# A change to a kernel

A Trainium2 kernel in raw Bass. Each change is traced through the code before it is run; then its result is given, and at the end why.

## The inputs

From the reference program:

~~~python
D_MODEL = 2048
BATCH = 1
SEQ = 256
DEPTH = 1
N_META = 16
GRID_W = 64
ROW_WIN = 8
COL_WIN = 16
NA_HEAD_DIM = 64
NA_WIDTH = D_MODEL // 2
NA_HEADS = NA_WIDTH // NA_HEAD_DIM
SSM_WIDTH = D_MODEL // 2
SSM_GROUP = 16
SSM_GROUPS = SSM_WIDTH // SSM_GROUP
SSM_STATE = 64
DT_MIN = 1e-3
DT_MAX = 1e-1
D_FF = ((8 * D_MODEL // 3 + 255) // 256) * 256
CONV_W = 3
RMS_EPS = 1e-6
IN_SPLITS = [NA_WIDTH, 2 * NA_WIDTH, 3 * NA_WIDTH, 3 * NA_WIDTH + SSM_WIDTH,
             3 * NA_WIDTH + SSM_WIDTH + D_MODEL]
IN_COLS = 3 * NA_WIDTH + SSM_WIDTH + 2 * D_MODEL
kernel_name = "hybrid_natten_s5_convffn_encoder"
_drawn_inputs = setup_inputs
def setup_inputs(seed: int = 0) -> dict:
    key = jax.random.key(seed)
    ks = jax.random.split(key, 24)
    f32 = jnp.float32
    G, N, C = SSM_GROUPS, SSM_STATE, SSM_GROUP
    def nrm(k, shape, scale):
        return jax.random.normal(k, shape, f32) * scale
    n_idx = jnp.arange(N, dtype=f32)
    lam_re = -0.5 + 0.01 * jax.random.normal(ks[5], (DEPTH, 2, G, N), f32)
    lam_im = math.pi * n_idx + 0.01 * jax.random.normal(ks[6], (DEPTH, 2, G, N), f32)
    log_step = jax.random.uniform(ks[7], (DEPTH, 2, G), f32, math.log(DT_MIN), math.log(DT_MAX))
    b_scale = (2.0 * C) ** -0.5
    c_scale = (2.0 * N) ** -0.5
    return {
        "x": nrm(ks[0], (BATCH, SEQ, D_MODEL), 1.0),
        "meta_tokens": nrm(ks[1], (N_META, D_MODEL), 1.0),
        "norm1_g": 1.0 + nrm(ks[2], (DEPTH, D_MODEL), 0.02),
        "w_in": nrm(ks[3], (DEPTH, D_MODEL, IN_COLS), D_MODEL ** -0.5),
        "na_rpb": nrm(ks[4], (DEPTH, NA_HEADS, 2 * ROW_WIN - 1, 2 * COL_WIN - 1), 0.02),
        "ssm_lam_re": lam_re,
        "ssm_lam_im": lam_im,
        "ssm_log_step": log_step,
        "ssm_b_re": nrm(ks[8], (DEPTH, 2, G, N, C), b_scale),
        "ssm_b_im": nrm(ks[9], (DEPTH, 2, G, N, C), b_scale),
        "ssm_c_re": nrm(ks[10], (DEPTH, 2, G, C, N), c_scale),
        "ssm_c_im": nrm(ks[11], (DEPTH, 2, G, C, N), c_scale),
        "ssm_d": nrm(ks[12], (DEPTH, SSM_WIDTH), 1.0),
        "w_glu": nrm(ks[13], (DEPTH, SSM_WIDTH, SSM_WIDTH), SSM_WIDTH ** -0.5),
        "w_proj_na": nrm(ks[14], (DEPTH, NA_WIDTH, D_MODEL), NA_WIDTH ** -0.5),
        "w_proj_ssm": nrm(ks[15], (DEPTH, SSM_WIDTH, D_MODEL), SSM_WIDTH ** -0.5),
        "w_out": nrm(ks[16], (DEPTH, D_MODEL, D_MODEL), D_MODEL ** -0.5),
        "norm2_g": 1.0 + nrm(ks[17], (DEPTH, D_MODEL), 0.02),
        "w_up": nrm(ks[18], (DEPTH, D_MODEL, 2 * D_FF), D_MODEL ** -0.5),
        "conv_w": nrm(ks[19], (DEPTH, CONV_W, D_FF), CONV_W ** -0.5),
        "conv_b": nrm(ks[20], (DEPTH, D_FF), 0.01),
        "w_down": nrm(ks[21], (DEPTH, D_FF, D_MODEL), D_FF ** -0.5),
        "final_g": 1.0 + nrm(ks[22], (D_MODEL,), 0.02),
    }
def setup_inputs(seed=0):
    import zlib
    import numpy as np
    out = dict(_drawn_inputs(seed))
    spreads = {}
    factors = {'norm1_g': 8.0,
     'na_rpb': 23.808,
     'ssm_lam_re': 64.0,
     'ssm_lam_im': 27.286,
     'ssm_log_step': 25.911,
     'ssm_b_re': 39.76,
     'ssm_b_im': 39.432,
     'ssm_c_re': 39.392,
     'ssm_c_im': 39.568,
     'norm2_g': 3.647,
     'conv_b': 23.946,
     'final_g': 7.971}
    for name, (base, spread) in spreads.items():
        noise = np.random.default_rng([zlib.crc32(name.encode()), seed]).standard_normal(out[name].shape)
        drawn = base * np.exp(spread * noise) if base else spread * noise
        out[name] = __import__('jax').numpy.asarray(drawn.astype(out[name].dtype))
    for name, factor in factors.items():
        out[name] = (out[name] * factor).astype(out[name].dtype)
    return out
~~~

## The kernel

This version passes the check below. Parts that the changes do not touch are left out, as marked.

~~~python
import math
from contextlib import ExitStack
import numpy as np
import concourse.bass as bass
from concourse import mybir
D_MODEL = 2048
SEQ = 256
N_META = 16
GRID_W = 64
ROW_WIN = 8
COL_WIN = 16
DH = 64
HEADS = (D_MODEL // 2) // DH
HALF = D_MODEL // 2
GROUP = 16
GROUPS = HALF // GROUP
STATE = 64
D_FF = ((8 * D_MODEL // 3 + 255) // 256) * 256
EPS = 1e-6
SEED = 4
DIRS = 2
P = 128
L = N_META + SEQ
LIVE = N_META - 2
NL = L - LIVE
KT = D_MODEL // P
KH = HALF // P
FT = D_FF // P
DEPTH = 4
UNIT = 1024
CB = 256
UKT = UNIT // CB
G_SCAN = 6
G_SSM = 2
G_ATT = 2 * KT // 2 - G_SCAN - G_SSM
# ... lines 36 to 41 stand in the diff
PPU = PAIRS // (4 * G_SSM)
GRID_ROWS = SEQ // GRID_W
# ... lines 44 to 55 left out
def encoder_block(nc, x, meta, norm1_g, w_in, rpb, lam_re, lam_im, log_step, b_re, b_im, c_re, c_im,
                  ssm_d, w_glu, w_proj_na, w_proj_ssm, w_out, norm2_g, w_up, conv_w, conv_b, w_down,
                  final_g, out):
    F = mybir.dt.float32
    R = mybir.dt.float32r
# ... lines 61 to 63 left out
    ds = bass.ds
# ... lines 65 to 71 left out
    with ctx:
        def sem(name):
            return ctx.enter_context(nc.semaphore(name))
        base = (nc.sbuf_base + 31) // 32 * 32
        cursor = [base]
        def keep(name, shape, dt=F):
            t = nc.alloc_sbuf_tensor_at(name, shape, dt, offset=cursor[0])
            cursor[0] += (int(np.prod(shape[1:])) * 4 + 31) // 32 * 32
            return t
# ... lines 81 to 83 left out
        hnh = keep("act_hi", [P, KT, L], R)
        hnl = keep("act_lo", [P, KT, L], R)
        o_tr = cursor[0]
        tr = keep("norm_ring", [P, DEPTH, L])
# ... lines 88 to 93 stand in the diff
        gains = keep("gains", [P, 2 * KT])
# ... lines 95 to 100 stand in the diff
            return nc.alloc_sbuf_tensor_at(name, shape, dt, offset=arena + off)
        xtok = at("x_tokens", 0, [P, 3, D_MODEL])
        X = at("scan_states", 0, [P, NCH + 1, 2 * DIRS, PAIRS])
        gate_ssm = at("gate_ssm", 0, [P, KT, NL])
        ygh = at("gelu_hi", 16512, [P, KH, NL], R)
        ygl = at("gelu_lo", 16512 + 8256, [P, KH, NL], R)
        o_y = 35328
        yT = at("y_ssm", o_y, [P, KH, L])
        x0T = at("x_feature_major", o_y, [P, KT, L])
        braw = at("b_raw", 24576, [P, 2, DIRS * PAIRS, GROUP])
        o_u = o_y + KH * L * 4
        U = at("u_chunks", o_u, [P, PAIRS, NCH])
        stg = at("qkv_stage", o_u + 8704, [P, 2, 2, L])
        vst = at("v_stage", o_u + 8704 + 4352, [P, 3, CB])
# ... lines 115 to 118 left out
        BB = at("b_bar", o_p, [P, DIRS * PAIRS, 3, GROUP])
        CC = at("c_slots", o_p + 12288, [P, DIRS * PAIRS, 3, GROUP])
# ... lines 121 to 123 left out
        o_r = o_p + 32256
        cnat = at("c_rows", o_r, [P, DIRS, KH, 2, STATE])
# ... lines 126 to 134 left out
        t1p = at("t1_p", o_r, [P, 320])
        t2p = at("t2_p", o_r + 1280, [P, 320])
# ... lines 137 to 150 stand in the diff
        vs = at("v_ring", o_a + 4256, [P, 2, 3, P])
        bi = at("bias_ring", o_a + 7328, [P, 4, EWIN, GRID_W])
        S = at("scores", o_a + 13472, [P, 2, 2, L])
# ... lines 154 to 169 left out
        xT = at("xT", o_x, [P, KT, L])
# ... lines 171 to 174 left out
        ps = ctx.enter_context(nc.psum_tensor("ps", [P, 8, 512], F))
        s_x = [sem(f"x_loaded_{h}") for h in range(2)]
        s_gain = sem("gains_loaded")
        s_gtp = sem("gains_transposed")
        s_gcp = sem("gains_copied")
        s_par = sem("params_loaded")
        s_fg = sem("final_gain_loaded")
        s_raw = [sem(f"unit_loaded_{i}") for i in range(DEPTH)]
        s_hi = sem("unit_hi_made")
        s_lo = sem("unit_split")
# ... lines 185 to 197 stand in the diff
        s_xre = sem("xT_reloaded")
        s_rows = sem("rows_ready")
        s_ptp = sem("params_transposed")
        s_pcp = sem("params_copied")
        s_pd = sem("param_step_dve")
# ... lines 203 to 205 left out
        s_u = sem("u_chunks_ready")
        s_kev = sem("qkv_block_copied")
        s_kst = sem("qk_stored")
        s_vtd = sem("v_block_copied")
        s_vtp = sem("v_transposed")
        s_vcp = sem("v_copied")
        s_vst = sem("v_stored")
        s_wd = sem("w_fwd_made")
        s_wp = sem("w_bwd_made")
        s_wtp = sem("w_transposed")
        s_wts = sem("w_copied")
        s_sps = sem("chunk_inputs_summed")
        s_ssb = sem("chunk_inputs_copied")
        s_scan = sem("scan_done")
        s_bz = sem("b_masked_zeroed")
        s_bb = sem("b_masked_filled")
        s_gd = sem("g_fwd_made")
        s_gp = sem("g_bwd_made")
        s_kps = sem("kernel_summed")
        s_tm = sem("toeplitz_copied")
        s_yps = sem("y_summed")
        s_ysb = sem("y_copied")
        s_ysa = sem("y_copied_by_act")
# ... lines 229 to 237 left out
        s_nm = sem("row_max_ready")
# ... lines 239 to 241 left out
        s_ptsb = sem("probs_copied")
        s_pv = sem("pv_summed")
        s_ah = sem("attn_hi_made")
        s_al = sem("attn_lo_made")
# ... lines 246 to 254 left out
        s_g = sem("gates_made")
# ... lines 256 to 260 left out
        s_mx = sem("mix_made")
        s_mh = sem("mix_hi_made")
        s_ml = sem("mix_lo_made")
        s_h1 = sem("h1_block_added")
# ... lines 265 to 267 left out
        s_ge = sem("hidden_gelu_made")
        s_fm = sem("hidden_made")
        s_fh = sem("hidden_hi_made")
        s_fl = sem("hidden_lo_made")
# ... lines 272 to 279 left out
        U_U, U_V, U_K, U_Q, U_G = 0, 16, 32, 48, 64
# ... lines 281 to 286 left out
        ITERS_IN = 2
# ... lines 288 to 352 left out
        def hi_unit(act, base_u, k):
            act.wait_ge(s_raw[k % DEPTH], base_u * 4 + 16 * (k // DEPTH + 1))
            if not (isinstance(base_u, int) and base_u + k < DEPTH):
                act.wait_ge(s_used, base_u + (k - DEPTH + 1))
            act.activation(slot(whi, k), slot(raw, k), ACT.Copy).then_inc(s_hi, 1)
        def lo_unit(pool, base_u, k):
            pool.wait_ge(s_hi, base_u + (k + 1))
            pool.tensor_tensor(slot(wlo, k), slot(raw, k), slot(whi, k).bitcast(F), ALU.subtract).then_inc(s_lo, 1)
        def split_loop(eng, unit, first, iters, per):
# ... lines 362 to 374 stand in the diff
            full = [P, 2, n, GROUP]
            a = t1[:, 0:4 * n * GROUP].rearrange("p (q r n c) -> p q r n c", q=2, r=2, c=GROUP)
# ... lines 377 to 387 left out
        def w_make(eng, pair, sl, d, t1, t2):
            return matrices(eng, Wn, pwW, BB, 1, 0, pair, sl, d, t1, t2)
        def g_make(eng, pair, sl, d, t1, t2):
            return matrices(eng, Gn, pwG, CC, 0, 1, pair, sl, d, t1, t2)
        def y_copy(copy, eng, p, i, k, half, done):
            eng.wait_ge(s_yps, p + (k + 1 + SEED))
            b = k % PB
            for j in range(half * CHUNK // 2, (half + 1) * CHUNK // 2):
                dst = yT[32 * b:32 * b + 32, ds(i + k // PB, 1), :].rearrange("p a (c j) -> p j (a c)", j=CHUNK)[:, j, :]
                last = copy(dst, ps[32 * j:32 * j + 32, 6 + k % 2, 0:NCH])
# ... lines 398 to 404 stand in the diff
            pool.memset(padt[:, :], 0.0)
            pool.drain()
            pool.affine_select(out=ident[:, :], in_=ident[:, :], compare_op=ALU.not_equal, fill=1.0,
                               base=0, pattern=[[-1, P]], channel_multiplier=1).then_inc(s_const, 1)
# ... lines 409 to 416 left out
            for r in range(QROWS):
                m = mask[r * GRID_W:(r + 1) * GRID_W, COL_WIN:GRID_W]
                pool.affine_select(out=m, in_=m, compare_op=ALU.is_ge, fill=MASKED,
# ... lines 420 to 429 stand in the diff
                           rpb[0, :, ROW_WIN - GRID_ROWS:ROW_WIN - GRID_ROWS + DROWS, :]).then_inc(s_pad2, 16)
            split_loop(pool, lo_unit, U_U, ITERS_IN, 8)
            split_loop(pool, lo_unit, U_V, ITERS_IN - 1, 8)
            def w_bwd(p, k):
# ... lines 434 to 444 stand in the diff
                lo_unit(pool, U_K - 8 + DEPTH, k)
            with pool.Fori(0, ITERS_IN - 1) as i:
# ... lines 447 to 485 left out
            split_loop(pool, lo_unit, U_PROJ, 4, 8)
            split_loop(pool, lo_unit, U_OUT, 4, 8)
            split_loop(pool, lo_unit, U_UP, FT // 4, 16)
# ... lines 489 to 525 stand in the diff
            act.dma_start(drow[:, :], ssm_d[0].rearrange("(q c) -> q c", q=PAIRS)).then_inc(s_par, 16)
            for n in range(3):
# ... lines 528 to 555 stand in the diff
            act.wait_ge(s_pcp, 2)
# ... lines 557 to 559 left out
            act.activation(v(9), v(7), ACT.Sin, scale=0.5).then_inc(s_pa, 1)
            for d in range(DIRS):
                for q in range(2):
                    n = 2 * d + q
                    act.wait_ge(s_ctp, n + 1)
                    for h in range(2):
                        hs = slice(64 * h, 64 * h + 64)
                        for sl, part, sign in ((0, 0, 1.0), (1, 1, -1.0), (2, 0, -1.0)):
                            src = ps[64 * part:64 * part + 64, 4 + n, :].rearrange("p (q g c) -> p q g c", g=2, c=GROUP)
                            last = act.activation(CC[hs, d * PAIRS + 16 * q:d * PAIRS + 16 * (q + 1), sl, :],
                                                  src[:, :, h, :], ACT.Copy, scale=sign)
                    last.then_inc(s_ccp, 1)
            def v_copy(i, k, start):
                act.wait_ge(s_vtp, 2 * i + (k + 1 + SEED))
# ... lines 574 to 583 stand in the diff
                              vst[:, 0:2, :]).then_inc(s_vst, 16)
                act.dma_start(v_d[2 * P:L, ds(col, CB)], vst[0:N_META, 2, :]).then_inc(s_vst, 16)
# ... lines 586 to 605 left out
            def wt_copy(p, k):
                act.wait_ge(s_wtp, p + (k + 1 + SEED))
                act.wait_ge(s_sps, p + (k - 1 + SEED))
                act.activation(WT[:, k % 2, :, :].rearrange("p a b -> p (a b)"), ps[:, 4 + k % 2, :], ACT.Copy)\
                   .then_inc(s_wts, 1)
            def k_blocks(i, start):
                for k in range(8):
                    wt_copy(16 * i, 2 * k)
# ... lines 614 to 620 stand in the diff
                        store_block(i, k // 4, L, 0, k_d, km, N_META)
            k_blocks(0, True)
            with act.Fori(1, ITERS_IN) as i:
                k_blocks(i, False)
            with act.Fori(0, ITERS_IN) as i:
# ... lines 626 to 644 stand in the diff
                    src = BB[hs, :, 1:3, :].rearrange("p (d q) r c -> p d q r c", d=DIRS)[:, :, ds(p + k, 1), :, :]
                    last = act.activation(Bm[hs, k % GSLOTS, :, :, GROUP * h:GROUP * (h + 1)],
                                          src.rearrange("p d q r c -> p d (q r) c"), ACT.Copy)
                last.then_inc(s_bb, 1)
            act.wait_ge(s_bz, 1)
# ... lines 650 to 662 left out
            def tm_block(i, last):
                for k in range(4):
                    for n in range(PPU * k, PPU * (k + 1), 2):
                        for pair in (n, n + 1):
                            tm_copy(4 * PPU * i, pair)
                            if not (last and pair >= 4 * PPU - GSLOTS):
                                b_copy(4 * PPU * i, pair + GSLOTS)
# ... lines 670 to 676 stand in the diff
            def att_load(b, j):
# ... lines 678 to 681 left out
                act.dma_start(vs[0:N_META, j, 2, :], v_d[2 * P:L, ds(b * P, P)]).then_inc(s_qkv[j], 16)
# ... lines 683 to 704 left out
            def att_iteration(i, start, last):
                for k in range(4):
# ... lines 707 to 710 left out
                    if k % 2 == 0 and (k or not start):
                        att_hi(i, k // 2 - 1)
# ... lines 713 to 720 stand in the diff
            act.wait_ge(s_vst, 16 * 8)
            act.wait_ge(s_ysb, PAIRS + SEED)
# ... lines 723 to 764 left out
            for i in range(4):
                for k in range(2):
                    for n in range(4):
                        hi_unit(act, (U_OUT + DEPTH) + 8 * i, 4 * k + n)
                    act.wait_ge(s_h1, 2 * i + (k + 1 + SEED))
                    for m in range(2):
                        tile = 4 * i + (2 * k + m)
                        act.activation(hnh[:, ds(tile, 1), 0:NL].rearrange("p k n -> p (k n)"),
                                       xT[:, ds(tile, 1), LIVE:L].rearrange("p k n -> p (k n)"), ACT.Copy,
# ... lines 774 to 780 stand in the diff
                for k in range(2):
# ... lines 782 to 805 left out
            for n in range(KT // 2):
                act.wait_ge(s_ot, n + 1)
                act.activation(sqt[:, n % 2, :], ps[:, n, :], ACT.Square, accum_out=fin[:, 0, n:n + 1]).then_inc(s_sum, 1)
                act.drain()
            act.wait_ge(s_var, 3)
            act.activation(fin[:, 1, 4:6], fin[:, 1, 2:4], ACT.Sqrt).then_inc(s_sd, 1)
            act.wait_ge(s_rs, 1)
# ... lines 813 to 840 stand in the diff
            dve.wait_ge(s_ptp, 1)
# ... lines 842 to 936 left out
            dve.nop().then_inc(s_pd, 1)
# ... lines 938 to 944 stand in the diff
                dst = X[:, 1:NCH + 1, :, ds(p + k, 1)].rearrange("p c r q -> p (r q) c")
                src = ps[:, 6 + k % 2, 0:4 * NCH].rearrange("p (r c) -> p r c", c=NCH)
                dve.tensor_copy(dst[:, 0:2, :], src[:, 0:2, :])
                dve.tensor_copy(dst[:, 2:4, :], src[:, 2:4, ::-1]).then_inc(s_ssb, 1)
            dve.wait_ge(s_bz, 1)
            w_fwd(0, 0)
            w_fwd(0, 2)
            def in_block(i, last):
                for k in range(0, 8, 2):
                    s_copy(8 * i, k)
                    s_copy(8 * i, k + 1)
                    if not (last and k >= 8 - WSLOTS):
# ... lines 957 to 966 stand in the diff
            parts = ps[:, 4, 2 * half:4 * half].rearrange("p (o d r q) -> p d o r q", o=2, d=DIRS, r=2)
            def scan_step(c):
                here = X[:, c, :, :].rearrange("p r q -> p (r q)").unsqueeze(1).to_broadcast([P, 2, half])
                after = X[:, c + 1, :, :].rearrange("p (d r) q -> p d r q", d=DIRS)
                dve.tensor_tensor(prod, here, step, ALU.mult)
                for r in range(2):
                    dve.drain()
                    dve.tensor_tensor(after, after, parts[:, :, :, r, :], ALU.add)
                dve.drain()
# ... lines 976 to 991 stand in the diff
            dve.tensor_scalar(smf, ps[0:2, 2:4, 0:P], SCALE, None, ALU.mult)
# ... lines 993 to 1004 left out
            def out_block(i, last):
                for k in range(0, 4 * PPU, 2):
                    for n in (k, k + 1):
                        y_copy(dve.tensor_copy, dve, 4 * PPU * i, 4 * PPU // PB * i, n, 0, s_ysb)
                    if not (last and k >= 4 * PPU - GSLOTS):
# ... lines 1010 to 1019 stand in the diff
                dve.wait_ge(s_ptps, 4 * i + (k - 1 + SEED))
# ... lines 1021 to 1044 left out
            def att_iteration(i, start):
                for k in range(4):
                    att_scores(i, k)
                    if start and k == 0:
                        dve.wait_ge(s_ysa, PAIRS + SEED)
                        dve.wait_ge(s_ygh, 1)
                        dve.tensor_tensor(ygl[:, :, :], yT[:, :, LIVE:L], ygh[:, :, :].bitcast(F), ALU.subtract).then_inc(s_ygl, 1)
# ... lines 1052 to 1057 stand in the diff
            att_lo(HEADS // 4 - 1, 1)
            dve.wait_ge(s_m8, 1)
            dve.tensor_tensor(anl[:, :, 0:2], ps[:, 3, 0:2 * KH].rearrange("p (b t) -> p b t", t=2),
                              anh[:, :, 0:2].bitcast(F), ALU.subtract).then_inc(s_mal, 1)
# ... lines 1062 to 1162 left out
        def _(pe):
# ... lines 1164 to 1166 left out
            def half_unit(base_u, k, q, units, m, xh, xl, lo, n, bank):
                if m == 0:
                    pe.wait_ge(s_lo, base_u + (k + 1))
                for t in range(UKT):
                    kt = q * UKT + t
                    cols = slice(t * CB + m * P, t * CB + (m + 1) * P)
                    o = ps[:, bank, 0:n]
                    low = xl[kt // KH][:, kt % KH, lo:lo + n] if isinstance(xl, tuple) else xl[:, kt, lo:lo + n]
                    mm(o, slot(whi, k)[:, cols], xh[:, kt, lo:lo + n], start=kt == 0, stop=False)
                    mm(o, slot(whi, k)[:, cols], low, start=False, stop=False)
                    ins = mm(o, slot(wlo, k)[:, cols], xh[:, kt, lo:lo + n], start=False, stop=kt == units * UKT - 1)
                if m == 1:
                    ins.then_inc(s_used, 1)
            def product(base_u, k0, units, xh, xl, lo, n, banks, split_before=None, split=s_nl):
                for q in range(units):
                    if split_before is not None:
# ... lines 1183 to 1213 stand in the diff
            for n in range(2):
                nc.tensor.transpose(ps[:, 7, 48 + 88 * n:48 + 88 * (n + 1)], crow[:, n, :], ident[0:88, 0:88])
# ... lines 1216 to 1407 left out
            with pe.Fori(0, 4) as i:
                for k in range(2):
                    pe.wait_ge(s_mx, 4 * i + (2 * k - 2 + SEED))
                    product(U_PROJ + 8 * i, 4 * k, 2, anh, anl, 0, NL, (4 * k, 4 * k + 1))
                    pe.wait_ge(s_zl, KH)
                    product(U_PROJ + 8 * i, 4 * k + 2, 2, zh, zl, 0, NL, (4 * k + 2, 4 * k + 3))
            def out_blocks(i, start):
                for k in range(2):
                    pe.wait_ge(s_h1, 2 * i + (k - 1 + SEED))
# ... lines 1417 to 1428 stand in the diff
                    pe.wait_ge(s_fm, 4 * i + (2 * k - 2 + SEED))
                    product(U_UP + 16 * i, 8 * k, 4, hnh, hnl, 0, NL, (4 * k, 4 * k + 1), KT + SEED)
                    product(U_UP + 16 * i, 8 * k + 4, 4, hnh, hnl, 2, SEQ, (4 * k + 2, 4 * k + 3))
            def down(base_u, kt, k, first, final):
                pe.wait_ge(s_lo, base_u + (k + 1))
# ... lines 1434 to 1462 left out
def kernel(**inputs):
# ... lines 1464 to 1469 left out
    for name in _INS:
        a = _np.ascontiguousarray(inputs[name])
        arrays[f"in_{name}"] = a
        args.append(nc.dram_tensor(f"in_{name}", a.shape, _mybir.dt.from_np(a.dtype), kind="ExternalInput").ap())
    args.append(nc.dram_tensor("out_h", (1, SEQ, D_MODEL), _mybir.dt.float32, kind="ExternalOutput").ap())
# ... lines 1475 to 1477 left out
~~~

## The check

Each version is built for the chip and then run in the instruction-level simulator with its race detector on. The run must end, and the outputs must be finite and agree with the reference within bounds. A version can fail by a data race, a semaphore race, a deadlock, NaN or inf, wrong values, a read of memory that it has not written, or a refusal by the build. The simulator fills memory that was never written with NaN and refuses most reads of bytes that still belong to an earlier tile.

## Change 1, to the kernel above

~~~diff
--- before.py
+++ after.py
@@ -36,6 +36,7 @@
 CHUNK = 4
 NCH = L // CHUNK
 PAIRS = GROUPS // 2
+SCAN_STEPS = 9
 WSLOTS = 4
 GSLOTS = 4
 PB = P // (2 * GROUP)
@@ -88,6 +89,8 @@
         vm = nc.alloc_sbuf_tensor_at("v_meta", [N_META, KH, P], F, offset=o_tr)
         o_sq = cursor[0]
         sq = keep("square_ring", [P, 2, L])
+        dg = nc.alloc_sbuf_tensor_at("scale_diagonals", [P, 3, P], F, offset=o_sq)
+        sqj = nc.alloc_sbuf_tensor_at("token_squares_out", [P, HALF], F, offset=o_tr)
         rstd = keep("rstd", [P, L])
         ident = keep("ident", [P, P])
         ones = keep("ones", [P, P])
@@ -95,6 +98,7 @@
         cvw = keep("conv_params", [P, 4 * FT])
         mask = keep("col_mask", [P, GRID_W])
         stat = keep("att_stats", [P, 4, 2, 2])
+        tst = keep("token_stats", [P, 3, 4])
         arena = (cursor[0] + 31) // 32 * 32
         def at(name, off, shape, dt=F):
             assert off % 32 == 0 and arena + off + int(np.prod(shape[1:])) * 4 <= nc.sbuf_usable_end, (name, off)
@@ -137,14 +141,15 @@
         Tm = at("toeplitz", o_r + 2560, [P, 2, P])
         Bm = at("b_masked", o_r + 3584, [P, GSLOTS, DIRS, 2, 2 * GROUP])
         o_g = o_r + 6656
-        Wn = at("w_nat", o_g, [P, WSLOTS, DIRS, 2, P])
+        Wn = at("w_nat", o_y, [P, WSLOTS, DIRS, 2, P])
         WT = at("w_tr", o_g + 8192, [P, 2, 2 * DIRS, P])
         pwW = at("pow_in", o_r + 21088, [P, DIRS * PAIRS, 2, CHUNK])
         gate_na = at("gate_na", o_g, [P, KT, NL])
         t1v = nc.alloc_sbuf_tensor_at("t1_v", [P, 320], F, offset=o_sq)
-        t2v = nc.alloc_sbuf_tensor_at("t2_v", [P, 320], F, offset=o_sq + 1280)
-        qm = nc.alloc_sbuf_tensor_at("q_meta", [P, KH, 2], F, offset=o_sq + 2560)
-        km = nc.alloc_sbuf_tensor_at("k_meta", [P, KH, N_META], F, offset=o_sq + 2624)
+        t2w = at("t2_w", o_g, [P, 256])
+        t2v = at("t2_v", o_r + 21088, [P, 320])
+        qm = nc.alloc_sbuf_tensor_at("q_meta", [P, KH, 2], F, offset=o_sq + 1280)
+        km = nc.alloc_sbuf_tensor_at("k_meta", [P, KH, N_META], F, offset=o_sq + 1344)
         o_a = o_p
         qs = at("q_ring", o_a, [P, 2, NL])
         ks = at("k_ring", o_a + 2080, [P, 2, L])
@@ -185,13 +190,16 @@
         s_used = sem("unit_consumed")
         s_const = sem("constants_made")
         s_xtp = sem("x_transposed")
+        s_tsq = sem("token_squares_made")
+        s_dg = sem("scale_diagonals_made")
+        s_rb = sem("scale_spread")
+        s_sc = sem("block_scaled")
         s_xt = sem("xT_copied")
         s_sq = sem("squares_made")
         s_ss = sem("squares_summed")
         s_sq_used = sem("square_tile_summed")
         s_var = sem("variance_made")
         s_sd = sem("deviation_made")
-        s_nt = sem("norm_tile_made")
         s_nh = sem("norm_hi_made")
         s_nl = sem("norm_lo_made")
         s_spill = sem("xT_spilled")
@@ -362,13 +370,6 @@
             with eng.Fori(0, iters) as i:
                 for k in range(per):
                     unit(eng, (first + DEPTH) + per * i, k)
-        def norm_lo(pool, which, n):
-            with pool.Fori(0, KT // DEPTH) as i:
-                for k in range(DEPTH):
-                    pool.wait_ge(s_nh, DEPTH * i + (KT * which + k + 1))
-                    pool.tensor_tensor(hnl[:, ds(DEPTH * i + k, 1), 0:n].rearrange("p k n -> p (k n)"), tr[:, k, 0:n],
-                                       hnh[:, ds(DEPTH * i + k, 1), 0:n].rearrange("p k n -> p (k n)").bitcast(F),
-                                       ALU.subtract).then_inc(s_nl, 1)
         def matrices(eng, dst, powers, tab, first, second, pair, sl, d, t1, t2):
             n = powers.shape[3]
             dq = ds(pair + d * PAIRS, 2)
@@ -398,7 +399,6 @@
             last.then_inc(done, 1)
         @block.gpsimd
         def _(pool):
-            pool.sem_inc(s_nl, SEED)
             pool.memset(ones[:, :], 1.0).then_inc(s_const, 1)
             pool.memset(ident[:, :], 0.0)
             pool.memset(mask[:, :], 0.0)
@@ -420,10 +420,8 @@
                                    base=COL_WIN // 2 - 1 - COL_WIN, pattern=[[-1, far]], channel_multiplier=1)
                 pool.drain()
             pool.drain()
-            for k in range(DEPTH - 1):
+            for k in range(DEPTH):
                 lo_unit(pool, 0, k)
-            norm_lo(pool, 0, L)
-            lo_unit(pool, 0, DEPTH - 1)
             pool.dma_start(pad_d, padt[:, 0:PADW]).then_inc(s_pad1, 16)
             pool.wait_ge(s_pad1, 16)
             pool.dma_start(pad_d[:, GRID_W - COL_WIN:GRID_W - COL_WIN + RPB_COLS].rearrange("(h d) c -> h d c", h=HEADS),
@@ -434,11 +432,12 @@
                 pool.wait_ge(s_wtp, p + (k - WSLOTS + 2 + SEED))
                 w_make(pool, p + k, k % WSLOTS, 1, t1p, t2p).then_inc(s_wp, 2)
                 pool.drain()
-            pool.wait_ge(s_pd, 1)
+            pool.wait_ge(s_spill, 16)
+            pool.memset(Wn[:, :, :, :, :], 0.0)
             pool.wait_ge(s_ccp, 4)
-            pool.memset(Wn[:, :, :, :, :], 0.0)
             pool.memset(Bm[:, :, :, :, :], 0.0).then_inc(s_bz, 1)
             pool.drain()
+            pool.wait_ge(s_pd, 1)
             for k in range(8):
                 if k in (3, 5):
                     w_bwd(0, k - 3)
@@ -489,37 +488,10 @@
             split_loop(pool, lo_unit, U_DOWN, FT // 2 - 1, 4)
         @block.scalar
         def _(act):
-            for seeded in (s_ptsb, s_g, s_ge, s_u, s_kev, s_vtd, s_vcp, s_wts, s_tm, s_ysa):
+            for seeded in (s_ptsb, s_ge, s_kev, s_vtd, s_vcp, s_wts, s_tm, s_ysa):
                 act.sem_inc(seeded, SEED)
             for n, g in enumerate((norm1_g[0], norm2_g[0])):
                 act.dma_start(grow[n * KT:(n + 1) * KT, :], g.rearrange("(k p) -> k p", p=P)).then_inc(s_gain, 16)
-            def squares(src, tile, t, ring, k, lo, n):
-                act.wait_ge(s_sq_used, t + (SEED - ring.shape[1]))
-                act.activation(ring[:, k, 0:n], src[:, ds(tile, 1), lo:lo + n].rearrange("p k n -> p (k n)"),
-                               ACT.Square).then_inc(s_sq, 1)
-            def norm_root(which, n):
-                act.wait_ge(s_var, which + 1)
-                act.activation(rstd[:, 0:n], rstd[:, 0:n], ACT.Sqrt).then_inc(s_sd, 1)
-            def norm_hi(which, n):
-                with act.Fori(0, KT // DEPTH) as i:
-                    for k in range(DEPTH):
-                        act.wait_ge(s_nt, DEPTH * i + (KT * which + k + 1))
-                        act.activation(hnh[:, ds(DEPTH * i + k, 1), 0:n].rearrange("p k n -> p (k n)"),
-                                       tr[:, k, 0:n], ACT.Copy).then_inc(s_nh, 1)
-            def root_table():
-                act.drain()
-                act.activation(stat[:, 0, 0, 0:1], ones[:, 0:1], ACT.Sqrt)
-            act.wait_ge(s_const, 1)
-            root_table()
-            with act.Fori(0, KT // DEPTH) as i:
-                for k in range(DEPTH):
-                    act.wait_ge(s_xt, DEPTH * i + (k + 1))
-                    squares(x0T, DEPTH * i + k, DEPTH * i + (k + 1), tr, k, 0, L)
-            for k in range(DEPTH - 1):
-                hi_unit(act, 0, k)
-            norm_root(0, L)
-            norm_hi(0, L)
-            hi_unit(act, 0, DEPTH - 1)
             act.dma_start(rows[:, 0, :], lam_re[0].rearrange("d (q g) n -> (d q) (g n)", g=2)).then_inc(s_par, 16)
             act.dma_start(rows[:, 1, :], lam_im[0].rearrange("d (q g) n -> (d q) (g n)", g=2)).then_inc(s_par, 16)
             act.dma_start(lst[:, 0:2], log_step[0].rearrange("d (q g) -> (d q) g", g=2)).then_inc(s_par, 16)
@@ -528,28 +500,46 @@
                 act.dma_start(crow[n % 2 * FT:(n % 2 + 1) * FT, n // 2, :],
                               conv_w[0, n].rearrange("(k p) -> k p", p=P)).then_inc(s_par, 16)
             act.dma_start(crow[FT:2 * FT, 1, :], conv_b[0].rearrange("(k p) -> k p", p=P)).then_inc(s_par, 16)
+            def squares(src, tile, t, ring, k, lo, n):
+                act.wait_ge(s_sq_used, t + (SEED - ring.shape[1]))
+                act.activation(ring[:, k, 0:n], src[:, ds(tile, 1), lo:lo + n].rearrange("p k n -> p (k n)"),
+                               ACT.Square).then_inc(s_sq, 1)
+            def norm_root(which, n):
+                act.wait_ge(s_var, which + 1)
+                act.activation(rstd[:, 0:n], rstd[:, 0:n], ACT.Sqrt).then_inc(s_sd, 1)
+            def root_table():
+                act.drain()
+                act.activation(stat[:, 0, 0, 0:1], ones[:, 0:1], ACT.Sqrt)
+            act.wait_ge(s_const, 1)
+            root_table()
+            act.wait_ge(s_gcp, 1)
+            for k in range(KT):
+                act.wait_ge(s_xt, k + 1)
+                act.activation(hnh[:, k, :], x0T[:, k, :], ACT.Copy, scale=gains[:, k:k + 1]).then_inc(s_nh, 1)
+                if k % 4 == 1:
+                    hi_unit(act, 0, k // 4)
+            for t, n in ((0, P), (1, P), (2, N_META)):
+                for h in range(2):
+                    act.wait_ge(s_x[h], 64)
+                    act.activation(sqj[0:n, :], xtok[0:n, t, h * HALF:(h + 1) * HALF], ACT.Square,
+                                   accum_out=tst[0:n, t, h:h + 1]).then_inc(s_tsq, 1)
+                    act.wait_ge(s_tsq, 2 * t + h + 1)
+            act.wait_ge(s_var, 1)
+            act.activation(tst[:, :, 2], tst[:, :, 2], ACT.Sqrt).then_inc(s_sd, 1)
+            loads = []
             for r, b in enumerate((b_re, b_im)):
                 for d in range(DIRS):
-                    act.dma_start(braw[:, r, d * PAIRS:(d + 1) * PAIRS, :],
-                                  b[0, d].rearrange("(q g) n c -> (g n) q c", g=2)).then_inc(s_par, 16)
+                    loads.append((braw[:, r, d * PAIRS:(d + 1) * PAIRS, :], b[0, d].rearrange("(q g) n c -> (g n) q c", g=2)))
             for r, c in enumerate((c_re, c_im)):
                 for d in range(DIRS):
-                    act.dma_start(cnat[:, d, :, r, :],
-                                  c[0, d].rearrange("(k g) c n -> (g c) k n", k=KH)).then_inc(s_par, 16)
-            act.wait_ge(s_spill, 16)
-            with act.Fori(0, ITERS_IN) as i:
-                for k in range(2):
-                    for n in range(4):
-                        hi_unit(act, (U_U + DEPTH) + 8 * i, 4 * k + n)
-                    act.wait_ge(s_used, 8 * i + (U_U + 4 * (k + 1)))
-                    for m in range(2):
-                        for b in range(PB):
-                            for j in range(CHUNK):
-                                src = ps[32 * b:32 * b + 32, 2 * k + m, 0:L].rearrange("p (c j) -> p j c", j=CHUNK)
-                                pair = i * (4 * PB) + ((2 * k + m) * PB + b)
-                                last = act.activation(U[32 * j:32 * j + 32, ds(pair, 1), :].rearrange("p a c -> p (a c)"),
-                                                      src[:, j, :], ACT.Copy)
-                    last.then_inc(s_u, 1)
+                    loads.append((cnat[:, d, :, r, :], c[0, d].rearrange("(k g) c n -> (g c) k n", k=KH)))
+            for k in range(8):
+                hi_unit(act, U_U + DEPTH, k)
+                dst, src = loads[k]
+                act.dma_start(dst, src).then_inc(s_par, 16)
+            with act.Fori(1, ITERS_IN) as i:
+                for k in range(8):
+                    hi_unit(act, (U_U + DEPTH) + 8 * i, k)
             v = lambda n: prm[:, n, :]
             act.wait_ge(s_pcp, 1)
             act.activation(v(3), v(2), ACT.Exp).then_inc(s_pa, 1)
@@ -574,10 +564,11 @@
                 if not start:
                     act.wait_ge(s_vst, 64 * i + 32 * k)
                 b = 4 + 2 * (k % 2)
-                act.activation(vst[:, 0:2, :], ps[:, b, :].rearrange("p (a b) -> p a b", a=2), ACT.Copy)
-                act.activation(vst[0:N_META, 2, :], ps[0:N_META, b + 1, 0:CB], ACT.Copy)
+                for t in range(2):
+                    act.activation(vst[:, t, :], ps[:, b, t * CB:(t + 1) * CB], ACT.Copy, scale=tst[:, t, 3:4])
+                act.activation(vst[0:N_META, 2, :], ps[0:N_META, b + 1, 0:CB], ACT.Copy, scale=tst[0:N_META, 2, 3:4])
                 act.activation(vm[:, ds(4 * i + 2 * k, 2), :].rearrange("p a b -> p (a b)"),
-                               ps[0:N_META, b, 0:CB], ACT.Copy).then_inc(s_vcp, 1)
+                               ps[0:N_META, b, 0:CB], ACT.Copy, scale=tst[0:N_META, 0, 3:4]).then_inc(s_vcp, 1)
                 act.wait_ge(s_vcp, 2 * i + (k + 1 + SEED))
                 col = i * (2 * CB) + k * CB
                 act.dma_start(v_d[0:2 * P, ds(col, CB)].rearrange("(k p) c -> p k c", p=P),
@@ -614,7 +605,7 @@
                     wt_copy(16 * i, 2 * k + 1)
                     hi_unit(act, (U_K + DEPTH) + 8 * i, k)
                     if k % 4 == 3:
-                        act.wait_ge(s_used, 8 * i + (U_K + k + 1))
+                        act.wait_ge(s_sc, 2 * i + (k // 4 + 1))
                         act.wait_ge(s_vtp, 4 + SEED)
                         if not start:
                             act.wait_ge(s_kst, 64 * i)
@@ -626,19 +617,10 @@
                 for k in range(2):
                     for n in range(4):
                         hi_unit(act, (U_Q + DEPTH) + 8 * i, 4 * k + n)
-                    act.wait_ge(s_used, 8 * i + (U_Q + 4 * (k + 1)))
+                    act.wait_ge(s_sc, 2 * i + (4 + k + 1))
                     act.wait_ge(s_kst, 64 * i + 128)
                     store_block(i, k, NL, 4, q_d, qm, 2)
-            def gate_block(gate, f, base_u, used, banks):
-                act.wait_ge(s_used, base_u + used)
-                act.activation(gate[:, ds(f, 2), :], ps[:, banks:banks + 2, 0:NL], ACT.Copy).then_inc(s_g, 1)
-            with act.Fori(0, G_SCAN // 2) as i:
-                for k in range(2):
-                    for n in range(4):
-                        hi_unit(act, (U_G + DEPTH) + 8 * i, 4 * k + n)
-                    if k == 0:
-                        act.wait_ge(s_ssb, PAIRS + SEED)
-                    gate_block(gate_na, 4 * i + 2 * k, 8 * i, U_G + 4 * (k + 1), 2 * k)
+            split_loop(act, hi_unit, U_G, G_SCAN // 2, 8)
             def b_copy(p, k):
                 for h in range(2):
                     hs = slice(64 * h, 64 * h + 64)
@@ -670,7 +652,6 @@
                         for pair in (n, n + 1):
                             y_copy(act_copy, act, 4 * PPU * i, 4 * PPU // PB * i, pair, 1, s_ysa)
                     hi_unit(act, (U_G + DEPTH + 4 * G_SCAN) + 4 * i, k)
-                gate_block(gate_na, 2 * i + 2 * G_SCAN, 4 * i, U_G + 4 * G_SCAN + 4, 0)
             with act.Fori(0, G_SSM - 1) as i:
                 tm_block(i, False)
             tm_block(G_SSM - 1, True)
@@ -713,8 +694,6 @@
                         if not (last and k):
                             att_load(2 * i + (k // 2 + 1), (k // 2 + 1) % 2)
                     hi_unit(act, (att_u + DEPTH) + 8 * i, 2 * k + 1)
-                    if k % 2 == 1:
-                        gate_block(gate_ssm, 4 * i + (k - 1), 8 * i, att_u + 2 * (k + 1), 6)
                     att_pt(i, k)
             act.wait_ge(s_pad3, 16 * GRID_W)
             act.wait_ge(s_kst, 16 * 16)
@@ -774,7 +753,7 @@
                                        scale=gains[:, ds(tile + KT, 1)]).then_inc(s_nh, 1)
                     for m in range(2):
                         tile = 4 * i + (2 * k + m)
-                        squares(xT, tile, tile + (KT + 1), sq, m, LIVE, NL)
+                        squares(xT, tile, tile + 1, sq, m, LIVE, NL)
             root_table()
             norm_root(1, NL)
             with act.Fori(0, FT // 4) as i:
@@ -813,28 +792,61 @@
             act.activation(otok[:, 1, :], otok[:, 1, :], ACT.Copy, scale=fin[:, 1, 7:8]).then_inc(s_oc1, 1)
         @block.vector
         def _(dve):
-            for seeded in (s_nm, s_al, s_mx, s_h1, s_fm, s_fl, s_ssb, s_ysb):
+            for seeded in (s_nl, s_u, s_g, s_nm, s_al, s_mx, s_h1, s_fm, s_fl, s_ssb, s_ysb):
                 dve.sem_inc(seeded, SEED)
+            dve.wait_ge(s_gtp, 1)
+            dve.tensor_copy(gains[:, :], ps[:, 7, 0:2 * KT]).then_inc(s_gcp, 1)
+            dve.wait_ge(s_gcp, 1)
+            def x_lo(k):
+                dve.wait_ge(s_nh, k + 1)
+                dve.scalar_tensor_tensor(out=hnl[:, k, :], in0=ps[:, 4 + k % 3, 0:L], scalar=gains[:, k:k + 1],
+                                         in1=hnh[:, k, :].bitcast(F), op0=ALU.mult, op1=ALU.subtract).then_inc(s_nl, 1)
             for k in range(KT):
                 dve.wait_ge(s_xtp, k + 1)
-                dve.tensor_copy(x0T[:, k, :], ps[:, k % 4, 0:L]).then_inc(s_xt, 1)
+                dve.tensor_copy(x0T[:, k, :], ps[:, 4 + k % 3, 0:L]).then_inc(s_xt, 1)
+                if k:
+                    x_lo(k - 1)
+            x_lo(KT - 1)
+            dve.memset(tst[:, 2, :], 1.0)
+            dve.wait_ge(s_tsq, 6)
+            dve.drain()
+            dve.tensor_tensor(tst[:, :, 2], tst[:, :, 0], tst[:, :, 1], ALU.add)
+            dve.drain()
+            dve.tensor_scalar(tst[:, :, 2], tst[:, :, 2], 1.0 / D_MODEL, EPS, ALU.mult, ALU.add).then_inc(s_var, 1)
+            dve.wait_ge(s_sd, 1)
+            dve.reciprocal(tst[:, :, 3], tst[:, :, 2])
+            dve.drain()
+            for t in range(3):
+                last = dve.tensor_scalar(dg[:, t, :], ident[:, :], tst[:, t, 3:4], None, ALU.mult)
+            last.then_inc(s_dg, 1)
+            dve.wait_ge(s_rb, 1)
+            dve.tensor_copy(rstd[:, :], ps[:, 6, 0:L])
+            dve.drain()
+            def scale_block(banks, lo, done):
+                n = L - lo
+                two = ps[:, banks:banks + 2, 0:n]
+                dve.tensor_tensor(two, two, rstd[:, lo:L].unsqueeze(1).to_broadcast([P, 2, n]), ALU.mult).then_inc(done, 1)
+            def gate_block(gate, f, banks):
+                two = gate[:, f:f + 2, :] if isinstance(f, int) else gate[:, ds(f, 2), :]
+                dve.tensor_tensor(two, ps[:, banks:banks + 2, 0:NL],
+                                  rstd[:, LIVE:L].unsqueeze(1).to_broadcast([P, 2, NL]), ALU.mult).then_inc(s_g, 1)
+            dve.wait_ge(s_spill, 16)
+            for n in range(2 * ITERS_IN):
+                dve.wait_ge(s_used, U_U + 4 * (n + 1))
+                for m in range(2):
+                    for b in range(PB):
+                        rows32 = slice(32 * b, 32 * b + 32)
+                        for j in range(CHUNK):
+                            src = ps[rows32, 2 * (n % 2) + m, 0:L].rearrange("p (c j) -> p j c", j=CHUNK)
+                            last = dve.tensor_tensor(U[32 * j:32 * j + 32, (2 * n + m) * PB + b, :], src[:, j, :],
+                                                     rstd[rows32, :].rearrange("p (c j) -> p j c", j=CHUNK)[:, j, :], ALU.mult)
+                last.then_inc(s_u, 1)
             def norm(which, n):
-                dve.wait_ge(s_ss, which + 1)
+                dve.wait_ge(s_ss, which)
                 dve.tensor_scalar(rstd[:, 0:n], ps[:, 6, 0:n], 1.0 / D_MODEL, EPS, ALU.mult, ALU.add).then_inc(s_var, 1)
-                if which == 0:
-                    dve.wait_ge(s_gtp, 1)
-                    dve.tensor_copy(gains[:, :], ps[:, 7, 0:2 * KT]).then_inc(s_gcp, 1)
                 dve.wait_ge(s_sd, which + 1)
                 dve.reciprocal(rstd[:, 0:n], rstd[:, 0:n])
                 dve.drain()
-            norm(0, L)
-            with dve.Fori(0, KT // DEPTH) as i:
-                for k in range(DEPTH):
-                    dve.wait_ge(s_nl, DEPTH * i + SEED)
-                    dve.scalar_tensor_tensor(
-                        out=tr[:, k, :], in0=x0T[:, ds(DEPTH * i + k, 1), :].rearrange("p k n -> p (k n)"),
-                        scalar=gains[:, ds(DEPTH * i + k, 1)], in1=rstd[:, :],
-                        op0=ALU.mult, op1=ALU.mult).then_inc(s_nt, 1)
             dve.wait_ge(s_par, 16 * 16)
             dve.tensor_copy(rows[:, 2, :].rearrange("p (g n) -> p g n", g=2),
                             lst[:, 0:2].unsqueeze(2).to_broadcast([DIRS * PAIRS, 2, STATE])).then_inc(s_rows, 1)
@@ -938,7 +950,7 @@
             dve.memset(X[:, 0, :, :], 0.0)
             def w_fwd(p, k):
                 dve.wait_ge(s_wtp, p + (k - WSLOTS + 2 + SEED))
-                w_make(dve, p + k, k % WSLOTS, 0, t1v, t2v).then_inc(s_wd, 2)
+                w_make(dve, p + k, k % WSLOTS, 0, t1v, t2w).then_inc(s_wd, 2)
                 dve.drain()
             def s_copy(p, k):
                 dve.wait_ge(s_sps, p + (k + 1 + SEED))
@@ -957,10 +969,15 @@
                         w_fwd(8 * i, k + WSLOTS)
                     lo_unit(dve, (U_K + DEPTH) + 4 * i, k // 2)
             dve.wait_ge(s_lo, U_K + DEPTH)
-            with dve.Fori(0, PAIRS // 8 - 1) as i:
-                in_block(i, False)
-            in_block(PAIRS // 8 - 1, True)
-            dve.drain()
+            for i in range(PAIRS // 8):
+                in_block(i, i == PAIRS // 8 - 1)
+                dve.wait_ge(s_used, U_K + 4 * (i + 1))
+                scale_block(2 * (i % 2), 0, s_sc)
+            dve.drain()
+            def g_fwd(p, k):
+                dve.wait_ge(s_yps, p + (k - GSLOTS + 2 + SEED))
+                g_make(dve, p + k, k % GSLOTS, 0, t1v, t2v).then_inc(s_gd, 2)
+                dve.drain()
             half = DIRS * 2 * PAIRS
             step = ps[:, 4, 0:2 * half].rearrange("p (o n) -> p o n", o=2)
             prod = ps[:, 4, 2 * half:4 * half].rearrange("p (o n) -> p o n", o=2)
@@ -976,16 +993,21 @@
             dve.wait_ge(s_wts, PAIRS + SEED)
             dve.tensor_copy(step, A2[:, :, :, :, :].rearrange("p o d r q -> p o (d r q)"))
             dve.drain()
-            for c in range(NCH - 1):
-                scan_step(c)
-            dve.nop().then_inc(s_scan, 1)
-            def g_fwd(p, k):
-                dve.wait_ge(s_yps, p + (k - GSLOTS + 2 + SEED))
-                g_make(dve, p + k, k % GSLOTS, 0, t1v, t2v).then_inc(s_gd, 2)
-                dve.drain()
-            dve.wait_ge(s_bz, 2)
-            for k in range(0, GSLOTS, 2):
-                g_fwd(0, k)
+            for n in range(4 + G_SCAN):
+                for c in range(min(SCAN_STEPS * n, NCH - 1), min(SCAN_STEPS * (n + 1), NCH - 1)):
+                    scan_step(c)
+                if SCAN_STEPS * n < NCH - 1 <= SCAN_STEPS * (n + 1):
+                    dve.nop().then_inc(s_scan, 1)
+                if n == 4 + G_SCAN - 1:
+                    dve.wait_ge(s_bz, 2)
+                    for k in range(0, GSLOTS, 2):
+                        g_fwd(0, k)
+                if n < 4:
+                    dve.wait_ge(s_used, U_Q + 4 * (n + 1))
+                    scale_block(2 * (n % 2), LIVE, s_sc)
+                else:
+                    dve.wait_ge(s_used, U_G + 4 * (n - 3))
+                    gate_block(gate_na, 2 * (n - 4), 2 * (n % 2))
             dve.wait_ge(s_m1, 1)
             smf = sm[:, :, :, :].rearrange("p a b c -> p a (b c)")
             sm3 = sm[:, :, :, :].rearrange("p a b c -> p (a b) c")
@@ -1010,10 +1032,11 @@
                         g_fwd(4 * PPU * i, k + GSLOTS)
                     if k % PPU == PPU - 2:
                         lo_unit(dve, (U_G + DEPTH + 4 * G_SCAN) + 4 * i, k // PPU)
+                dve.wait_ge(s_used, U_G + 4 * G_SCAN + 4 * (i + 1))
+                gate_block(gate_na, 2 * i + 2 * G_SCAN, 0)
             dve.wait_ge(s_lo, U_G + DEPTH + 4 * G_SCAN)
-            with dve.Fori(0, G_SSM - 1) as i:
-                out_block(i, False)
-            out_block(G_SSM - 1, True)
+            for i in range(G_SSM):
+                out_block(i, i == G_SSM - 1)
             def att_scores(i, k):
                 dve.wait_ge(s_qk, 4 * i + (k + 1))
                 dve.wait_ge(s_bm, 4 * i + (k + 1))
@@ -1052,6 +1075,9 @@
                     att_norm(i, k)
                     if k % 2 == 0 and (k or not start):
                         att_lo(i, k // 2 - 1)
+                    if k % 2 == 1:
+                        dve.wait_ge(s_used, 8 * i + (U_G + 4 * (G_SCAN + G_SSM) + 2 * (k + 1)))
+                        gate_block(gate_ssm, 4 * i + (k - 1), 6)
             att_iteration(0, True)
             with dve.Fori(1, G_ATT // 2) as i:
                 att_iteration(i, False)
@@ -1183,31 +1209,43 @@
                         pe.wait_ge(split, split_before + UKT * (q + 1))
                     for m in range(2):
                         half_unit(base_u, k0 + q, q, units, m, xh, xl, lo, n, banks[m])
-            pe.wait_ge(s_const, 2)
-            for k in range(KT):
-                if k % KH == 0:
-                    pe.wait_ge(s_x[k // KH], 64)
-                if k >= 4:
-                    pe.wait_ge(s_xt, k - 3)
-                cs = slice(k * P, (k + 1) * P)
-                nc.tensor.transpose(ps[:, k % 4, 0:P], xtok[:, 0, cs], ident[:, :])
-                nc.tensor.transpose(ps[:, k % 4, P:2 * P], xtok[:, 1, cs], ident[:, :])
-                nc.tensor.transpose(ps[:, k % 4, 2 * P:L], xtok[0:N_META, 2, cs], ident[0:N_META, 0:N_META]).then_inc(s_xtp, 1)
             def norm_sum(t, first, last, ring, k, n):
                 pe.wait_ge(s_sq, t)
                 mm(ps[:, 6, 0:n], ones[:, :], ring[:, k, 0:n], start=first, stop=last).then_inc(s_sq_used, 1)
             def norm_summed(which):
-                pe.wait_ge(s_sq_used, KT * (which + 1) + SEED)
+                pe.wait_ge(s_sq_used, KT * which + SEED)
                 pe.nop().then_inc(s_ss, 1)
-            for k in range(KT):
-                norm_sum(k + 1, k == 0, k == KT - 1, tr, k % DEPTH, L)
-            norm_summed(0)
+            pe.wait_ge(s_const, 2)
             pe.wait_ge(s_gain, 32)
             nc.tensor.transpose(ps[:, 7, 0:2 * KT], grow[:, :], ident[0:2 * KT, 0:2 * KT]).then_inc(s_gtp, 1)
-            with pe.Fori(0, ITERS_IN) as i:
+            def x_transposes(k):
+                if k % KH == 0:
+                    pe.wait_ge(s_x[k // KH], 64)
+                if k >= 3:
+                    pe.wait_ge(s_nl, k - 2 + SEED)
+                cs = slice(k * P, (k + 1) * P)
+                b = 4 + k % 3
+                nc.tensor.transpose(ps[:, b, 0:P], xtok[:, 0, cs], ident[:, :])
+                nc.tensor.transpose(ps[:, b, P:2 * P], xtok[:, 1, cs], ident[:, :])
+                nc.tensor.transpose(ps[:, b, 2 * P:L], xtok[0:N_META, 2, cs], ident[0:N_META, 0:N_META]).then_inc(s_xtp, 1)
+            for k in range(4):
+                x_transposes(k)
+            for q in range(4):
+                pe.wait_ge(s_nl, UKT * (q + 1) + SEED)
+                for m in range(2):
+                    if q < 3:
+                        x_transposes(4 * q + 4 + 2 * m)
+                        x_transposes(4 * q + 5 + 2 * m)
+                    half_unit(U_U, q, q, 4, m, hnh, hnl, 0, L, m)
+            pe.wait_ge(s_dg, 1)
+            for t, n in ((0, P), (1, P), (2, N_META)):
+                ins = mm(ps[:, 6, t * P:t * P + n], ones[0:n, :], dg[0:n, t, 0:n], start=True, stop=True)
+            ins.then_inc(s_rb, 1)
+            product(U_U, 4, 4, hnh, hnl, 0, L, (2, 3))
+            with pe.Fori(1, ITERS_IN) as i:
                 for k in range(2):
                     pe.wait_ge(s_u, 2 * i + (k - 1 + SEED))
-                    product(U_U + 8 * i, 4 * k, 4, hnh, hnl, 0, L, (2 * k, 2 * k + 1), SEED)
+                    product(U_U + 8 * i, 4 * k, 4, hnh, hnl, 0, L, (2 * k, 2 * k + 1))
             pe.wait_ge(s_par, 16 * 16)
             pe.wait_ge(s_rows, 1)
             pe.wait_ge(s_gcp, 1)
@@ -1417,12 +1455,12 @@
                     product(U_OUT + 8 * i, 4 * k, 4, mxh, mxl, 0, NL, (2 * k, 2 * k + 1), 0, s_ml)
                     for m in range(2):
                         if k or not start:
-                            norm_sum(4 * i + (KT + 2 * k + m - 1), start and m == 0, False, sq, m, NL)
+                            norm_sum(4 * i + (2 * k + m - 1), start and m == 0, False, sq, m, NL)
             out_blocks(0, True)
             with pe.Fori(1, 4) as i:
                 out_blocks(i, False)
             for m in range(2):
-                norm_sum(2 * KT + m - 1, False, m == 1, sq, m, NL)
+                norm_sum(KT + m - 1, False, m == 1, sq, m, NL)
             norm_summed(1)
             with pe.Fori(0, FT // 4) as i:
                 for k in range(2):
~~~

### Trace

1. The diff, hunk by hunk.
   - Constants and buffers: `SCAN_STEPS`; `dg` over the square ring, `sqj` over the norm ring; `tst` [P,3,4].
   - `Wn` moves to `o_y`; `t2w` is new at `o_g`; `t2v` moves to `o_r + 21088`; `qm` and `km` shift.
   - Semaphores: `s_tsq`, `s_dg`, `s_rb`, `s_sc` are added and `s_nt` goes. The seeds of `s_nl`, `s_u`, `s_g` move to DVE.
   - Pool: `norm_lo` goes; the `Wn` memset waits for `s_spill`.
   - ACT: the `rows`, `lst`, `drow` and `crow` loads move earlier, and the B and C loads go between the hi units; hi parts come from `x0T` times gains; token squares go to `tst`; U copies and gate blocks go.
   - DVE: x copies through banks 4 to 6, `x_lo`, token statistics, `dg`, `rstd`, U scaling, scale and gate blocks between scan steps.
   - PE: transposes interleaved with the first product; matmul of `ones` and `dg` into bank 6; sum indices shift by KT.

2. Transposes. PE writes bank `4 + k % 3`. From k = 3 on it waits `s_nl >= k - 2 + SEED`, which `x_lo(k-3)` supplies. At k = 3, `x_lo(0)` has read bank 4; at k = 15, `x_lo(12)` has. ACT waits `s_xt`, and DVE waits `s_nh` before `x_lo`. PE q = 0 needs `x_lo(3)`, whose transpose was issued first; q = 1 needs `x_lo(7)`, from transposes 4 to 7 issued in q = 0. No cycle. Bank 7 holds only the gains, copied under `s_gtp`.

3. Bank 6 for the spread. PE has waited `s_nl >= 16 + SEED` at q = 3, so `x_lo(14)` is past its read. `s_dg` orders the `dg` writes, and `rstd` is copied after `s_rb`. The three matmuls write columns 0:128, 128:256 and 256:272. Each uses start=True and none accumulates afterwards, so the zero-region clearing that the Trainium skill's PSUM page describes does no harm.

4. Who writes `tst` first? ACT writes `accum_out=tst[0:n, t, h:h + 1]`; the last trips are t = 2, n = 16, columns 0 and 1. DVE writes `dve.memset(tst[:, 2, :], 1.0)`, 128 partitions by 4 columns. The overlap is partitions 0 to 15, columns 0 and 1 of row 2.

5. Does something order those two writes?
   - DVE reaches the memset after `x_lo(15)`, which waits `s_nh >= 16`. That puts the memset after ACT's last hi copy, which precedes the squares.
   - In the other direction, ACT's last DVE waits are `s_xt >= 16` and `s_gcp`. DVE raises `s_xt` to 16 before `x_lo(14)`, `x_lo(15)` and the memset.
   - Inside the squares loop ACT waits `s_x[h]`, which the input loads raise, and its own `s_tsq`.
   - The `hi_unit` calls at k = 1, 5, 9, 13 take units 0 to 3, below DEPTH with base 0, so they skip `s_used` and wait only `s_raw`. They also come before the squares.
   - DVE's `s_tsq >= 6` stands after the memset, and the memset increments nothing.
   
   The chain back to ACT is therefore missing. The Trainium skill's overview says engines run in parallel and synchronise only through semaphores. Four 1024-element squares before t = 2 make the memset likely to land first, but that is timing and not an order. Were the memset later, it would replace the last 16 tokens' sums by 1.0. This is an unordered write pair in SBUF.

6. Rest of the statistics. The add runs after `s_tsq >= 6` and a drain. ACT takes the root after `s_var >= 1`; DVE takes the reciprocal after `s_sd >= 1`. Column 3 of rows 0 and 1 is written before any read. ACT's later reads in `v_copy` come through `s_vtd`/`s_vtp`, whose products follow `s_dg` on PE.

7. Aliases in the square ring. `dg` takes 1536 bytes at `o_sq`; `t1v` takes 0:1280; `qm` takes 1280:1344; `km` takes 1344:1856 of 2176. DVE writes `t1v` only after `s_rb`, and ACT writes `qm`/`km` only after `s_sc`, past the `dg` reads. `sqj` is 4096 bytes in the 4352 of the norm ring; `vm` follows on the same ACT queue, several waits later.

8. `Wn` at `o_y` is 8192 bytes over `x0T`. Pool waits `s_spill >= 16` before its memset. DVE's `w_fwd` follows `s_bz`. `yT` is written only after the scan, when the W transposes have been consumed through `s_wts`.

9. `t2v` at `o_r + 21088` against `gate_na` at `o_g = o_r + 6656`. A gate tile is 258 * 4 = 1032 bytes, 16 tiles being 16512, so `gate_na` ends at `o_r + 23168`. Relative to `o_g`, `t2v` begins at 14432, and tile 13 covers 13416 to 14448. The last 16 bytes of tile 13, tokens 254 to 257, are the first four words of `t2v`.

10. When are those bytes written? During the scan f runs 0, 2, ..., 10, so tiles 0 to 11, clear of `t2v`. At the end of `out_block(0)` the gate goes to f = 12, tiles 12 and 13. Then `out_block(1, True)` has PPU = 4 and k from 0 to 14; k = 0 to 10 still call `g_fwd(...)` with `t2v`. The same queue overwrites the end of tile 13 after the gate was put there. `out_block(1)` then fills only tiles 14 and 15. If `matrices` uses `t2` from its first column, as `t1[:, 0:4 * n * GROUP]` does (its `t2` line is left out), four tokens of 128 gate features become scratch values, a fault on every schedule.

11. Scale blocks in PSUM. `scale_block` reads and writes one PSUM tensor with `rstd` in SBUF, so there is one PSUM input. ACT's `store_block` waits `s_sc` counts 1 to 4 for K and 5 to 8 for Q, matching DVE's eight increments. Scan steps: 10 trips of 9 cover 67 steps, with `s_scan` raised at n = 7.

12. Weighing. Step 5 is met first, near the start, and holds on every schedule for a detector that goes by semaphore order. Step 10's damage arrives much later. The forecast is a data race on `tst` between DVE's memset and ACT's accumulator output, with wrong values as the next candidate.

Verdict before the run: it fails with a data race (chance of passing: 5 in 100).

### Result

The version deadlocked.

~~~text
DeadlockException: Deadlock detected!
simulate(): machine quiescent with 32 timeline(s) still parked — deadlock:
  core 0 I-1263: parked on SemWait { wait: SyncWait { sync_type: semaphore, id: 111, ant_name: Some("unit_hi_made"), wait_mode: sem_ge_imm, wait_value: Some(2), wait_reg: None }, receive_overhead_ns: 35 }
  core 0 I-151: parked on SemWait { wait: SyncWait { sync_type: semaphore, id: 120, ant_name: Some("xT_copied"), wait_mode: sem_ge_imm, wait_value: Some(16), wait_reg: None }, receive_overhead_ns: 0 }
  core 0 I-2047: parked on SemWait { wait: SyncWait { sync_type: semaphore, id: 120, ant_name: Some("xT_copied"), wait_mode: sem_ge_imm, wait_value: Some(5), wait_reg: None }, receive_overhead_ns: 8 }
[cut]
~~~

## Trying a fix

The printed part shows waits on `xT_copied` for 5 and 16 and on `unit_hi_made` for 2; the rest is cut. ACT's k = 4 copy waits for the 5, and its `hi_unit(act, 0, 1)` stands behind that at k = 5. DVE gives the fifth `s_xt` only after `s_xtp >= 5`, from `x_transposes(4)`. PE issues that transpose in q = 0, behind `s_nl >= 4 + SEED`, which needs `x_lo(3)`. DVE calls `x_lo(3)` in trip k = 4, behind `s_xtp >= 5`. So the change's `x_lo(k - 1)` closes a PE and DVE cycle, which step 2 missed. The same slip recurs at q = 1 and 2. A repair must supply `x_lo(3)` without transpose 4. Calling `x_lo(k)` in its own trip cures every group and leaves PE's interleaving alone.

~~~diff
--- before.py
+++ after.py
@@ -805,7 +805,5 @@
                 dve.wait_ge(s_xtp, k + 1)
                 dve.tensor_copy(x0T[:, k, :], ps[:, 4 + k % 3, 0:L]).then_inc(s_xt, 1)
-                if k:
-                    x_lo(k - 1)
-            x_lo(KT - 1)
+                x_lo(k)
             dve.memset(tst[:, 2, :], 1.0)
             dve.wait_ge(s_tsq, 6)
~~~

Trip k now needs only transpose k and ACT's hi copy k, and ACT needs from DVE's loop only `s_xt` k + 1, so counts 4, 8, 12 and 16 of `s_nl` arrive before the next transposes are required. Bank reuse and totals stay the same. The cure brings the hidden faults within reach: the unordered `tst` writes of step 5, then `t2v` over the end of gate tile 13 in step 10. A data race is the likeliest outcome. Chance of passing: 12 in 100.

The patched version failed with a data race.

~~~text
RaceCondition: Single-core race (core 0)
WRITE(token_stats_66) without proper synchronization with prior op WRITE(token_stats_66) which is DVE instruction #34, but this WRITE is only synchronized with DVE instructions through #32.
Prior Instruction I-4089 : DVE Memset out=[dt.float32@token_stats_66_set+8:[[12, 128], [1, 4]]] mode=Const constant=1065353216 
Current Instruction I-2089 : ACT Activation wait:S[x_loaded_0]>=64 out=[dt.float32@token_squares_out_58_set:[[1024, 16], [1, 1024]], dt.float32@token_stats_66_set+8:[[12, 16], [1, 1]]] in=[dt.float32@x_tokens_67_set+4096:[[6144, 16], [1, 1024]], 0, 1, 0] func=ActivationFunctionType.Square  update:S[token_squares_made]++1
~~~

### A second try, on top of the first

The first fault is gone: ACT reached the token squares. Another that it hid now shows, the one in step 5. The prior op is DVE's memset, #34, on `tst[:, 2, :]`, offset 8 in rows of 12. The current one is ACT's square at t = 2, h = 0 into 16 partitions at offset 8. ACT is ordered after DVE only through #32, and the memset follows the last waited increment. A repair can put the memset before an increment that ACT waits for. At the head of DVE's stream it precedes `s_gcp` and every `s_xt`. Step 10's overlap is also real by arithmetic: gate tile 13 ends at `o_r` + 21104. `t2v`, last written before tiles 14 and 15, fits inside them at 21120 to 22400, within the old `pwW`.

~~~diff
--- before.py
+++ after.py
@@ -148,5 +148,5 @@
         t1v = nc.alloc_sbuf_tensor_at("t1_v", [P, 320], F, offset=o_sq)
         t2w = at("t2_w", o_g, [P, 256])
-        t2v = at("t2_v", o_r + 21088, [P, 320])
+        t2v = at("t2_v", o_r + 21120, [P, 320])
         qm = nc.alloc_sbuf_tensor_at("q_meta", [P, KH, 2], F, offset=o_sq + 1280)
         km = nc.alloc_sbuf_tensor_at("k_meta", [P, KH, N_META], F, offset=o_sq + 1344)
@@ -795,4 +795,5 @@
             for seeded in (s_nl, s_u, s_g, s_nm, s_al, s_mx, s_h1, s_fm, s_fl, s_ssb, s_ysb):
                 dve.sem_inc(seeded, SEED)
+            dve.memset(tst[:, 2, :], 1.0)
             dve.wait_ge(s_gtp, 1)
             dve.tensor_copy(gains[:, :], ps[:, 7, 0:2 * KT]).then_inc(s_gcp, 1)
@@ -806,5 +807,4 @@
                 dve.tensor_copy(x0T[:, k, :], ps[:, 4 + k % 3, 0:L]).then_inc(s_xt, 1)
                 x_lo(k)
-            dve.memset(tst[:, 2, :], 1.0)
             dve.wait_ge(s_tsq, 6)
             dve.drain()
~~~

ACT's `s_gcp` and `s_xt` waits now cover the memset, and DVE's later `s_tsq >= 6` covers the squares, so row 2 has an order both ways. The scratch move keeps 32-byte alignment, clears tile 13 by 16 bytes and ends before `pwW` did. No semaphore total changes. The risk left lies in the unrun remainder: unprinted PE waits around the K blocks, the scale blocks, and buffers whose lines are left out. Chance of passing: 62 in 100.

The patched version passed the check.

The run confirms that the patched version ends without deadlock or race and with values inside the bounds, in the simulator; it was not run on a chip. Both ordering faults are cured. The `t2v` move was never run alone, so it is not proven needed; whether the old place did damage also rests on the `t2` line of `matrices`, which is left out. Given up is DVE's lag of one trip: copy k + 1 now waits for ACT's hi copy k. Letting PE issue transpose 4q + 4, for q below 3, before its `s_nl` wait would keep it. So the first try was too strict in saying that a repair must supply `x_lo(3)` without transpose 4.

## Why change 1 failed

The deciding rule comes from the code's semaphore arithmetic: a wait is satisfiable only if whatever the increments it counts need from the waiting engine is issued before it. Before the change DVE's copy loop waited for nothing from ACT, and PE's products began after all the transposes. A chip would hang too (not run): the Trainium skill's page on debugging hangs lists unsatisfiable semaphore waits as a cause.

The second fault's rule: writes of two engines to the same bytes need a semaphore path between them, so the one meant to be first must precede an increment that the other engine waits for. `tst` is new in the change, so no earlier order covered it.

The trace in hindsight. Step 2 went wrong: "PE q = 0 needs `x_lo(3)`, whose transpose was issued first ... No cycle." It looked at the data that `x_lo(3)` reads and not at the wait that stands before it in DVE's loop.

Steps 4 and 5 find no order between the DVE memset of `tst` and ACT's accumulator output, and the second run reported exactly that pair. Step 12 ranked it as the first to be met, but it lay behind the deadlock.

The overlap of step 9 recounts correctly. The patched version starts `t2v` 14464 bytes past `o_g`, beyond tile 13's end at 14448. The damage that step 10 derives from it was tested by no run.

To carry over. When a consumer loop is software-pipelined, so that stage k - 1 is issued after the wait for input k, and the producer's loop is interleaved with other waits, write out for each producer wait the last input its increment needs in program order, and check that this input is issued before the wait.
